# A change to a kernel

A Trainium2 kernel in raw Bass. Each change is traced through the code before it is run; then its result is given, and at the end why.

## The inputs

From the reference program:

~~~python
D_MODEL = 1024
BATCH = 1
SEQ = 2048
DEPTH = 1
CTX_LEN = 256
GRID_W = 64
W_LRU = D_MODEL // 2
W_POOL = D_MODEL // 4
W_CONF = D_MODEL // 4
W_MIX = W_LRU + W_POOL + W_CONF
LRU_HEADS = 8
LRU_HD = W_LRU // LRU_HEADS
LRU_CONV = 4
LRU_C = 8.0
POOL_WINDOWS = (2, 4, 8, 16)
POOL_GROUPS = len(POOL_WINDOWS)
POOL_GD = W_POOL // POOL_GROUPS
CONF_K = 31
IN_WIDTHS = (W_LRU, W_LRU, W_POOL, W_POOL, W_CONF, W_CONF, W_CONF)
N_IN = sum(IN_WIDTHS)
IN_SPLITS = tuple(int(v) for v in np.cumsum(IN_WIDTHS)[:-1])
EPS = 1e-6
LN_EPS = 1e-5
kernel_name = "hybrid_lru_pool_conformer_dit"
~~~

The reference program's inputs, by name, type and shape:

~~~text
x: float32 [1, 2048, 1024]
c: float32 [1, 1024]
ctx: float32 [1, 256, 1024]
c_ctx: float32 [1024]
w_mod: float32 [1, 1024, 3072]
b_mod: float32 [1, 3072]
g_pre: float32 [1, 1024]
w_in: float32 [1, 1024, 2304]
lru_conv_w: float32 [1, 4, 512]
lru_conv_b: float32 [1, 512]
lru_wa: float32 [1, 2, 8, 64, 64]
lru_ba: float32 [1, 2, 512]
lru_wx: float32 [1, 2, 8, 64, 64]
lru_bx: float32 [1, 2, 512]
lru_lambda: float32 [1, 2, 512]
pool_w: float32 [1, 4, 64, 64]
pool_scale: float32 [1, 256]
conf_dw: float32 [1, 31, 256]
conf_dw_b: float32 [1, 256]
conf_ln_g: float32 [1, 256]
conf_ln_b: float32 [1, 256]
conf_pw: float32 [1, 256, 256]
w_out: float32 [1, 1024, 1024]
g_post: float32 [1, 1024]
~~~

## The kernel

This version passes the check below. Parts that the changes do not touch are left out, as marked.

~~~python
import concourse.bass as bass
from concourse import mybir
from contextlib import ExitStack
P = 128
D = 1024
SEQ = 2048
CTX = 256
KD = D // P
CH = 512
NCH = SEQ // CH
TPC = CH // P
NT_IN = 18
V_LRU, G_LRU, V_POOL, G_POOL, V_CONF, GG_CONF, G_CONF = 0, 4, 8, 10, 12, 14, 16
# ... lines 14 to 62 stand in the diff
    ACT = mybir.ActivationFunctionType
    ALU = mybir.AluOpType
    es = ExitStack()
    with es:
        base = (nc.sbuf_base + 31) // 32 * 32
        end = nc.sbuf_usable_end
        def at(name, shape, off, dt=f32):
            return nc.alloc_sbuf_tensor_at(name, shape, dt, offset=off)
# ... lines 71 to 73 left out
            def take(self, name, shape, dt=f32):
                t = at(name, shape, self.off, dt)
                n = 4
                for v in shape[1:]:
                    n *= v
                self.off += (n + 31) // 32 * 32
                assert self.off <= self.limit, (name, self.off, self.limit)
                return t
        fixed = Area(base, end)
        x0 = fixed.off
        xTh = fixed.take("xTh", [P, KD, SEQ], f32r)
        xTl = fixed.take("xTl", [P, KD, SEQ], f32r)
# ... lines 86 to 102 stand in the diff
        fbuf = a2.take("fbuf", [P, 4, CH])
        ident = a2.take("ident", [P, P])
        mrow = a2.take("mrow", [2, 2 * D])
        a3 = Area(r0, end)
# ... lines 107 to 111 left out
        Ib = a3.take("Ib", [P, 2, CH])
        Ab = a3.take("Ab", [P, 2, CH])
        Qb = a3.take("Qb", [P, 2, CH])
# ... lines 115 to 122 stand in the diff
        lr = a4.take("lr", [P, 2, 2, CH])
        lsh = a4.take("lsh", [P, 2, CH], f32r)
        lsl = a4.take("lsl", [P, 2, CH], f32r)
        ly = a4.take("ly", [P, 2, CH])
# ... lines 127 to 131 left out
        pdh = a4.take("pdh", [P, CH], f32r)
        pdl = a4.take("pdl", [P, CH], f32r)
        py = a4.take("py", [P, CH])
# ... lines 135 to 144 stand in the diff
        z1 = a5.off
        zh = a5.take("zh", [P, 2, KD, CH], f32r)
        zl = a5.take("zl", [P, 2, KD, CH], f32r)
        zsize = 4 * KD * CH
        wg = [at("wg0", [P, KD, CH], z1 + zsize), at("wg1", [P, KD, CH], z1 + 3 * zsize)]
        ab = Area(w0, r0)
# ... lines 151 to 157 stand in the diff
        sqj = a6.take("sqj", [P, D])
        gbc = a6.take("gbc", [P, D])
# ... lines 160 to 174 left out
        def par_col(name, i=0, n=1):
            return prm[:, PAR[name] + i:PAR[name] + i + n]
        bank = [es.enter_context(nc.psum_tensor(f"bank{i}", [P, CH], f32)) for i in range(8)]
        pu = bank[0:2]
# ... lines 179 to 182 left out
        lmu, lvar, lpo, pmb = bank[2], bank[3], bank[4:6], bank[6:8]
        ob = [bank[2:4], bank[4:6], bank[6:8]]
        gob = bank[0:2]
        def sem(name):
            return es.enter_context(nc.semaphore(name))
        s_par, s_id, s_posc = sem("params_in"), sem("ident_ready"), sem("poscol_in")
        s_wm = [sem(f"wmod_in{m}") for m in range(8)]
        s_mrow, s_modT = sem("mod_rows"), sem("mod_turned")
        s_cs, s_mod, s_sc, s_kl = sem("silu_c"), sem("mod_psum"), sem("scales_ready"), sem("lru_consts")
        s_xin = [sem(f"x_in{g}") for g in range(NCH + 1)]
        s_pr, s_pad, s_pcd = sem("posrow_in"), sem("posrow_added"), sem("poscol_added")
        s_sqh, s_ssum, s_el = sem("squares_half"), sem("square_sums"), sem("exp_lam")
# ... lines 195 to 201 stand in the diff
        s_v, s_cv = [sem(f"v_in{b}") for b in range(2)], sem("convolved")
# ... lines 203 to 210 stand in the diff
        s_la, s_mu, s_zc, s_lsq, s_var = sem("ln_in"), sem("ln_mean"), sem("ln_centred"), sem("ln_squares"), sem("ln_var")
        s_lsd, s_lzn, s_lsi, s_lhi, s_llo = sem("ln_root"), sem("ln_normed"), sem("ln_silu"), sem("ln_hi"), sem("ln_lo")
        s_lpw, s_lye, s_lys = sem("conf_product"), sem("conf_y"), sem("conf_y_stored")
        s_pa = sem("pair_sums")
        s_pvi, s_psm, s_pd, s_pdh, s_pdl = sem("pool_in"), sem("pool_sums"), sem("pool_diff"), sem("pool_hi"), sem("pool_lo")
# ... lines 216 to 230 left out
        def group_cols(g):
            return (c3, c3 + CTX) if g == 0 else ((g - 1) * CH, g * CH)
        def rows(g, i, k0, k1):
            if g == 0:
# ... lines 235 to 240 stand in the diff
            return ap.rearrange("p (k j) -> p k j", j=P)
        def early_w(t):
            if t < 2:
                return wh[:, t], wl[:, t]
# ... lines 245 to 255 stand in the diff
            return (None, None) if s == 0 else (s - 1, NCH - s)
        def xc_piece(c):
            return xc[:, 0:CTX] if c is None or c == "ctx" else xc[:, CTX + c * CH:CTX + (c + 1) * CH]
# ... lines 259 to 287 left out
        def _(sp):
            sp.dma_start(prm[:], par).then_inc(s_par, 16)
            def load_rows(g):
                src = ctx if g == 0 else x[(g - 1) * CH:g * CH, :]
                for i in range(GROUPS[g][1]):
                    sp.dma_start(rows(g, i, 0, KD), src[i * P:(i + 1) * P, :].rearrange("p (k j) -> p k j", j=P)).then_inc(s_xin[g], 16)
            def load_pos(g):
                if g >= 2:
# ... lines 296 to 304 stand in the diff
            for m in range(8):
                sp.dma_start(wm[:, m], w_mod[m]).then_inc(s_wm[m], 16)
# ... lines 307 to 320 left out
            load_w(3)
            load_rows(4)
# ... lines 323 to 344 stand in the diff
                    sp.wait_ge(s_zl, n - 2)
                if c == 0 and k == 4:
                    sp.wait_ge(s_pys, 32)
                if c == 0 and k == 6:
                    sp.wait_ge(s_lys, 32)
# ... lines 350 to 359 left out
            for kind, n in TAIL:
# ... lines 361 to 375 left out
                    load_item(n + 3)
                if kind == "item" and n == 0:
# ... lines 378 to 385 stand in the diff
                    sp.dma_start(y_dram[4 + i, :, c * CH:(c + 1) * CH], pyo[:]).then_inc(s_pys, 16)
                if kind == "pw":
                    sp.wait_ge(s_lye, 2 * n + 2)
                    for i in range(2):
                        sp.dma_start(y_dram[6 + i, :, n * CH:(n + 1) * CH], ly[:, i, :]).then_inc(s_lys, 16)
# ... lines 391 to 410 left out
        def _(pool):
            g = nc.gpsimd
            def round_hi(dst, src):
                return g.tensor_scalar(dst, src, 1.0, 1.0, ALU.mult, ALU.mult)
# ... lines 415 to 432 left out
            first, second = range(0, KD // 2), range(KD // 2, KD)
# ... lines 434 to 442 left out
                    add_rows(gi + 2)
                hi_group(gi, second)
# ... lines 445 to 450 stand in the diff
                g.dma_start(gwr[:], gate_w[t]).then_inc(s_gw, 16)
            def load_v(p):
                t, j = divmod(p, NCH + 1)
# ... lines 454 to 459 left out
                else:
                    a, b = max(c * CH - 2, 0), min((c + 1) * CH + 1, SEQ)
                    U = unit_of(V_LRU + t, NCH - 1)
# ... lines 463 to 496 left out
            def add_y(q):
# ... lines 498 to 500 left out
                for d, c in enumerate(step_chunks(s)):
                    pool.wait_ge(s_st, 2 * q + d + 1)
                    yc = yrow[:, c * CH:(c + 1) * CH]
                    g.tensor_tensor(out=yc, in0=yc, in1=Qb[:, d, :], op=ALU.add).then_inc(s_ya, 1)
# ... lines 505 to 531 stand in the diff
            load_v(1)
            gate_w_hi(0)
# ... lines 534 to 536 left out
            done_w = 5
            for q in range(STEPS):
# ... lines 539 to 548 left out
                    load_gate_w(t + 1)
                    load_v(after)
# ... lines 551 to 583 stand in the diff
                if n:
                    pool.wait_ge(s_pd, n)
                U = unit_of(V_POOL + i, NCH - 1)
                for back in (0, 1):
                    pool.wait_ge(s_us[(U - back) % 2], 16 * ((U - back) // 2 + 1))
                a, b = max(c * CH - PH, 0), min((c + 1) * CH + PH, SEQ)
                off = a - (c * CH - PH)
# ... lines 591 to 594 left out
                g.dma_start(pv[:, off:off + b - a], u_dram[V_POOL + i, :, a:b]).then_inc(s_pvi, 16)
# ... lines 596 to 602 stand in the diff
                pool.wait_ge(s_pool, zero_waits(n))
                pool.wait_ge(s_pvi, 16 * (n + 1))
                h = slice(64, 128)
                g.tensor_tensor(out=pa[:, 0:W2 - 1], in0=pv[:, 0:W2 - 1], in1=pv[:, 1:W2], op=ALU.add).then_inc(s_pa, 1)
# ... lines 607 to 620 left out
            def z_hi(n):
# ... lines 622 to 627 left out
                round_hi(zh[:, c % 2, k, :], yb[:, n % 3, :]).then_inc(s_zh, 1)
# ... lines 629 to 635 stand in the diff
                    pool_sums(2 * n)
# ... lines 637 to 658 left out
        def _(act):
            a = nc.scalar
            act.wait_ge(s_par, 16)
            a.activation(cs, par_col("c", 0, 16), ACT.Silu).then_inc(s_cs, 1)
            a.activation(lt[:, 0:8], par_col("lam", 0, 8), ACT.Abs).then_inc(s_el, 1)
# ... lines 664 to 675 stand in the diff
                    if gi == 0:
                        if i == 0:
                            act.wait_ge(s_xin[0], 16 * (CTX // P))
# ... lines 679 to 693 left out
            def modulate(gi, ks=range(KD)):
                n = GROUPS[gi][1] * P
                so = mo + (16 if gi == 0 else 0)
                for k in ks:
# ... lines 698 to 702 left out
                    a.activation(fbuf[:, idx % 4, 0:n], tp[idx % 4][:, 0:n], ACT.Identity,
                                 scale=col(so + k), bias=col(so + 8 + k)).then_inc(s_f, 1)
            def evac(U):
# ... lines 706 to 713 stand in the diff
                act.wait_ge(s_pg, q + 1)
                for d in range(2):
                    r = gr[q % 2][d][:, 0:n]
                    a.activation(r, r, ACT.Sigmoid, bias=par_col("lru_ba", 4 * d + t)).then_inc(s_sig, 1)
                for d in range(2):
                    if q:
                        act.wait_ge(s_st, 2 * (q - 1) + d + 1)
                    a.activation(Ib[:, d, 0:n], gi_[d][:, 0:n], ACT.Sigmoid,
                                 bias=par_col("lru_bx", 4 * d + t)).then_inc(s_sig, 1)
# ... lines 723 to 734 left out
            def roots(q):
                s = q % (NCH + 1)
                n = CTX if s == 0 else CH
                for d in range(2):
# ... lines 739 to 751 stand in the diff
            root(0)
            w_hi(1)
# ... lines 754 to 767 left out
            for gi in range(1, NCH + 1):
# ... lines 769 to 776 left out
                if gi == NCH:
# ... lines 778 to 793 stand in the diff
                    n += 1
                decays(q)
                while n < min(first + 2, upto):
# ... lines 797 to 819 left out
            def ln_swish(m):
                for i in range(2):
                    act.wait_ge(s_lzn, 2 * m + i + 1)
                    z = lr[:, m % 2, i, :]
                    a.activation(z, z, ACT.Silu, scale=par_col("ln_g", i),
                                 bias=par_col("ln_b", i)).then_inc(s_lsi, 1)
            def conf_evac(m):
                for i in range(2):
# ... lines 828 to 834 stand in the diff
                    act.wait_ge(s_pu, N_CU + len(UNITS))
                a.activation(woh[:, k, :], wor[:, k % 2, :], ACT.Copy).then_inc(s_woh, 1)
# ... lines 837 to 872 left out
        def _(dve):
            v = nc.vector
            chain = [0]
            def link(ins):
                chain[0] += 1
                ins.then_inc(s_dve, 1)
                dve.wait_ge(s_dve, chain[0])
            def stt(out, in0, sc, in1, op0, op1):
                return v.scalar_tensor_tensor(out=out, in0=in0, scalar=sc, in1=in1, op0=op0, op1=op1)
# ... lines 882 to 896 left out
            link(v.tensor_scalar(kp, sr, 8.0, None, ALU.mult))
            link(v.tensor_scalar(k2, sr, -16.0, None, ALU.mult))
            v.tensor_scalar(kn, sr, -8.0, None, ALU.mult).then_inc(s_kl, 1)
# ... lines 900 to 906 stand in the diff
                for i in range(TPC):
                    r = rows(gi, i, KD // 2, KD)
                    v.tensor_tensor(out=r, in0=r, in1=slices(posc[:]), op=ALU.add).then_inc(s_pcd, 1)
# ... lines 910 to 981 left out
                link(v.tensor_scalar(dst, vb[:, 0:n], w[0], par_col("conv_b", t), ALU.mult, ALU.add))
# ... lines 983 to 992 left out
            def scans(q):
                t, s = divmod(q, NCH + 1)
                n = CTX if s == 0 else CH
                for d, c in enumerate(step_chunks(s)):
# ... lines 997 to 1006 left out
                    A, B, O = Ab[:, d, 0:n], I, o
                    if d:
                        A, B, O = A[:, ::-1], B[:, ::-1], o[:, ::-1]
                    ins = v.tensor_tensor_scan(out=O, data0=A, data1=B, initial=0.0 if s == 0 else carry[:, d:d + 1],
                                               op0=ALU.mult, op1=ALU.add)
                    if s == NCH:
                        ins.then_inc(s_st, 1)
                    else:
                        link(ins)
# ... lines 1016 to 1044 stand in the diff
            for q in range(STEPS):
                t, s = divmod(q, NCH + 1)
                here, after = (NCH + 1) * t, (NCH + 1) * (t + 1)
                if s == 0:
                    conv(here + 2)
# ... lines 1050 to 1072 stand in the diff
                    dve.wait_ge(s_psm, n // 2 + 1)
                else:
                    W2, up, add = CH + 2 * PH, slice(64, 128), ALU.add
# ... lines 1076 to 1166 left out
        def _(pe):
            mm = nc.tensor.matmul
            def mm3(out, wh_, wl_, xh_, xl_, first, last):
                mm(out, wh_, xh_, start=first, stop=False)
                mm(out, wh_, xl_, start=False, stop=False)
                return mm(out, wl_, xh_, start=False, stop=last)
# ... lines 1173 to 1186 left out
            def transposes(gi, ks=range(KD)):
# ... lines 1188 to 1190 left out
                for k in ks:
# ... lines 1192 to 1194 left out
                    for i in range(GROUPS[gi][1]):
                        ins = nc.tensor.transpose(tp[idx % 4][:, i * P:(i + 1) * P],
                                                  rows(gi, i, k, k + 1)[:, 0, :], ident[:])
                    ins.then_inc(s_tp, 1)
            def project(U, h, l, xh, xl, n):
                if U >= 2:
                    pe.wait_ge(s_ev, U - 1)
                for k in range(KD):
                    ins = mm3(pu[U % 2][:, 0:n], h[:, k, :], l[:, k, :], xh[:, k], xl[:, k], k == 0, k == KD - 1)
# ... lines 1204 to 1209 stand in the diff
                cols = slice(c * CH, (c + 1) * CH)
                project(N_CU + n, wh[:, o % 2], wl[:, o % 2], xTh[:, :, cols], xTl[:, :, cols], CH)
# ... lines 1212 to 1237 left out
            for gi in range(1, NCH + 1):
                if gi < NCH:
                    transposes(gi + 1, first)
                unit(2 * gi - 2)
                if gi < NCH:
# ... lines 1243 to 1249 stand in the diff
                    q += 1
            assert q == STEPS
            for kind, n in TAIL:
                if kind == "unit":
# ... lines 1254 to 1260 stand in the diff
                        pe.wait_ge(s_st, 2 * STEPS)
                    for i in range(2):
                        ins = mm(lmu[:], onesk[:], la[:, i, :], start=(i == 0), stop=(i == 1))
                    ins.then_inc(s_mu, 1)
                if kind == "var":
# ... lines 1266 to 1268 left out
                    for i in range(2):
                        ins = mm(lvar[:], onesk[:], lq[:, i, :], start=(i == 0), stop=(i == 1))
                    ins.then_inc(s_var, 1)
                if kind == "pw":
                    pe.wait_ge(s_twl, 2)
                    pe.wait_ge(s_llo, 2 * n + 2)
                    if n:
# ... lines 1276 to 1282 stand in the diff
                    i, c = POOL_JOBS[n]
                    pe.wait_ge(s_twl, 2)
# ... lines 1285 to 1316 left out
        return np.concatenate([np.sin(ang), np.cos(ang)], axis=-1).astype(np.float32)
    row = enc(np.arange(SEQ) // 64).reshape(NCH, TPC, P, D // 2).transpose(0, 2, 1, 3)
    return np.ascontiguousarray(row), enc(np.arange(P) % 64)
def pool_edges():
    import numpy as np
    e = np.ones((P, 2, 2, PH), np.float32)
    for i, h, w in ((0, 0, 2), (0, 1, 4), (1, 0, 8), (1, 1, 16)):
        for t in range(PH):
            e[64 * h:64 * h + 64, i, 0, t] = w / min(w, t + w // 2)
# ... lines 1326 to 1331 stand in the diff
    from concourse import mybir as mb
    from concourse.bass_utils import run_bass_kernel_spmd
    a = {k: np.asarray(v) for k, v in inputs.items()}
    def cols(v):
        return v.reshape(-1, P).T
    c2 = np.stack([a["c"][0].reshape(KD, P), a["c_ctx"].reshape(KD, P)], axis=1).reshape(2 * KD, P).T
    par = np.concatenate([
# ... lines 1339 to 1345 stand in the diff
    pw = a["pool_w"][0].reshape(2, 2, 64, 64).transpose(1, 2, 0, 3)
    cw = a["conf_pw"][0].reshape(2, P, 2, P).transpose(1, 0, 2, 3).reshape(P, 4, P)
    pos_row, pos_col = position_tables()
    arrays = {
        "x": a["x"][0], "ctx": a["ctx"][0], "par": par,
# ... lines 1351 to 1357 stand in the diff
    f32 = mb.dt.float32
    feed, args = {}, []
    for name, v in arrays.items():
# ... lines 1361 to 1367 stand in the diff
    r = run_bass_kernel_spmd(nc, [feed], core_ids=[0])
    return r.results[0]["out_0"].reshape(1, SEQ, D)
~~~

## The check

Each version is built for the chip and then run in the instruction-level simulator with its race detector on. The run must end, and the outputs must be finite and agree with the reference within bounds. A version can fail by a data race, a semaphore race, a deadlock, NaN or inf, wrong values, a read of memory that it has not written, or a refusal by the build. The simulator fills memory that was never written with NaN and refuses most reads of bytes that still belong to an earlier tile.

## Change 1, to the kernel above

~~~diff
--- before.py
+++ after.py
@@ -14,49 +14,55 @@
 N_LRU = 4
 CONF_K = 31
 HALO = CONF_K // 2
+PHASES = 8
+NPH = SEQ // PHASES
+GROUP_CH = P // PHASES
+N_CONV = 256 // GROUP_CH
+REACH = (HALO + PHASES - 1) // PHASES
+SHIFTS = 2 * REACH + 1
 PH = 8
 EPS = 1e-6
 LN_EPS = 1e-5
 PAR = {}
 _n = 0
 for _name, _w in (("c", 16), ("b_mod", 16), ("g_pre", 8), ("lru_ba", 8), ("lru_bx", 8), ("lam", 8),
-                  ("conv_w", 16), ("conv_b", 4), ("pool_scale", 2), ("conf_dw", 2 * CONF_K),
-                  ("conf_dw_b", 2), ("ln_g", 2), ("ln_b", 2), ("pool_edge", 32)):
+                  ("conv_w", 16), ("conv_b", 4), ("pool_scale", 2), ("conf_dw_b", N_CONV),
+                  ("ln_g", 2), ("ln_b", 2), ("pool_edge", 32)):
     PAR[_name] = _n
     _n += _w
 N_PAR = _n
 ORDER = [0, 1, 12, 14, 13, 15, 2, 3, 8, 9, 4, 5, 6, 7, 10, 11, 16, 17]
-UNITS = [(o, c) for c in range(NCH) for o in (0, 1)] + [(o, c) for o in range(2, NT_IN) for c in range(NCH)]
+PROJECTIONS = [(o, c) for c in range(NCH) for o in (0, 1)] + [(o, c) for o in range(2, NT_IN) for c in range(NCH)]
 N_CU = N_LRU
+CONV_FROM = 18
+def unit_list():
+    units, convs = [], 0
+    for n, (o, c) in enumerate(PROJECTIONS):
+        units.append((o, c))
+        if n >= CONV_FROM and (n - CONV_FROM) % 2 == 0 and convs < N_CONV:
+            units.append(("conv", convs))
+            convs += 1
+    return units
+UNITS = unit_list()
+CONV_AT = [UNITS.index(("conv", g)) for g in range(N_CONV)]
+PROJ_AT = [UNITS.index(u) for u in PROJECTIONS]
+CONV_TILES = (V_CONF, V_CONF + 1, GG_CONF, GG_CONF + 1)
 def unit_of(tile, chunk):
     return N_CU + UNITS.index((ORDER.index(tile), chunk))
 STEPS = N_LRU * (NCH + 1)
 PIECES = ["ctx", 1, 0, NCH - 1, 2]
 LAST_PIECE = [0, 3, 4, 4, 4]
 LAST_USE = [0, 3, NCH, NCH, 3]
-CONF_FIRST = 3
-GATES_AFTER = [8 + 2 * min(q, CONF_FIRST) + 27 * max(q - CONF_FIRST, 0) // 10 for q in range(STEPS)]
-CONF_JOBS = [(i, c) for i in (0, 1) for c in range(NCH)]
-TAPS_IN_STEP = [13, 14, 18, 16, 13]
-def tap_plan():
-    taps = [(j, k) for j in range(len(CONF_JOBS)) for k in range(CONF_K)]
-    plan = [[] for _ in range(STEPS)]
-    for q in range(CONF_FIRST, STEPS):
-        n = TAPS_IN_STEP[q % (NCH + 1)] if q + 1 < STEPS else len(taps)
-        plan[q], taps = taps[:n], taps[n:]
-    first = [min(q for q in range(STEPS) if (j, 0) in plan[q]) for j in range(len(CONF_JOBS))]
-    last = [max(q for q in range(STEPS) if (j, CONF_K - 1) in plan[q]) for j in range(len(CONF_JOBS))]
-    return plan, first, last
-TAPS_BEHIND = 5
+GATES_AFTER = [PROJ_AT[8 + 23 * q // 10] for q in range(STEPS)]
+STEP_END = GATES_AFTER[1:] + [GATES_AFTER[-1] + 1]
+def convs_in_step(q, lead):
+    return [g for g in range(N_CONV) if GATES_AFTER[q] <= CONV_AT[g] - lead < STEP_END[q]]
 SIDE_BEHIND = ("mu", "pmm", "pw", "pool")
 SIDE_PIECES = 2
-TAP_PLAN, JOB_FIRST, JOB_LAST = tap_plan()
-JOB_LOAD = [CONF_FIRST - 1, CONF_FIRST] + [JOB_LAST[j - 2] + 1 for j in range(2, len(CONF_JOBS))]
-assert all(l < f for l, f in zip(JOB_LOAD, JOB_FIRST))
 def splits_before(q):
     t, s = divmod(q, NCH + 1)
     return (2 * NCH + 1) * t + (2 * s - 1 if s else 0)
-def mixer_kernel(nc, x, ctx, par, w_mod, b_gate, g_post, w_in, gate_w, pool_w, conf_pw, w_out,
+def mixer_kernel(nc, x, ctx, par, w_mod, b_gate, g_post, w_in, gate_w, pool_w, conv_dw, conf_pw, w_out,
                  pos_row, pos_col, u_dram, uc_dram, cv_dram, y_dram, out):
     f32 = mybir.dt.float32
     f32r = mybir.dt.float32r
@@ -86,17 +92,18 @@
         w0 = fixed.off
         wh = fixed.take("wh", [P, 2, KD, P], f32r)
         wl = fixed.take("wl", [P, 2, KD, P], f32r)
-        wraw = fixed.take("wraw", [P, KD, P])
         ustage = fixed.take("ustage", [P, 2, CH])
         prm = fixed.take("prm", [P, N_PAR])
         sml = fixed.take("sml", [P, 128])
         r0 = fixed.off
         wm = at("wm", [P, 8, KD, 256], x0)
         xg = at("xg", [P, KD, SEQ], x0 + 4 * KD * SEQ)
+        wraw = at("wraw", [P, 2, KD, P], w0 + 4 * 2 * KD * P)
         c3 = (NCH - 1) * CH
         a2 = Area(r0, end)
         cbuf = a2.take("cbuf", [P, CTX // P, KD, P])
         hcl = a2.take("hcl", [P, KD, CTX], f32r)
+        ewraw = at("ewraw", [P, 2, KD, P], a2.off)
         ewl = a2.take("ewl", [P, 2, KD, P], f32r)
         posr = a2.take("posr", [P, TPC, CH])
         posc = a2.take("posc", [P, CH])
@@ -115,8 +122,13 @@
         gwh = a3.take("gwh", [P, 4, P], f32r)
         gwl = a3.take("gwl", [P, 4, P], f32r)
         gwr = a3.take("gwr", [P, 4, 64])
-        czb = a3.take("czb", [P, 2, CH + 2 * HALO])
-        cgb = a3.take("cgb", [P, 2, CH + 2 * HALO])
+        cwh = a3.take("cvwh", [P, SHIFTS, P], f32r)
+        cwraw = at("cvwraw", [P, SHIFTS, P], a3.off)
+        cwl = a3.take("cvwl", [P, SHIFTS, P], f32r)
+        cg = at("cvg", [P, 2, NPH + 2 * REACH], a3.off)
+        czh = a3.take("cvzh", [P, 2, NPH + 2 * REACH], f32r)
+        cz = at("cvz", [P, 2, NPH + 2 * REACH], a3.off)
+        czl = a3.take("cvzl", [P, 2, NPH + 2 * REACH], f32r)
         a4 = Area(r0, end)
         la = a4.take("la", [P, 2, CH])
         lq = a4.take("lq", [P, 2, CH])
@@ -135,10 +147,11 @@
         pwr = a4.take("pwr", [P, 2, P])
         pwh = a4.take("pwh", [P, 2, P], f32r)
         pwl = a4.take("pwl", [P, 2, P], f32r)
-        cwr = a4.take("cwr", [P, 4, P])
-        cwh = a4.take("cwh", [P, 4, P], f32r)
-        cwl = a4.take("cwl", [P, 4, P], f32r)
+        pcwr = a4.take("pcwr", [P, 4, P])
+        pcwh = a4.take("pcwh", [P, 4, P], f32r)
+        pcwl = a4.take("pcwl", [P, 4, P], f32r)
         onesk = a4.take("onesk", [P, P])
+        crep = a4.take("crep", [P, KD, P])
         a5 = Area(x0, w0)
         woh = a5.take("woh", [P, KD, D], f32r)
         wol = a5.take("wol", [P, KD, D], f32r)
@@ -151,7 +164,6 @@
         wor = ab.take("wor", [P, 2, D])
         yb = ab.take("yb", [P, 3, CH])
         gb = ab.take("gb", [P, 3, CH])
-        crep = ab.take("crep", [P, KD, P])
         a6 = Area(r0, end)
         xres = a6.take("xres", [P, 2, D])
         tout = a6.take("tout", [P, 2, D])
@@ -195,7 +207,7 @@
         s_oss = sem("out_square_sum")
         s_sq, s_sd, s_xh = sem("squares"), sem("rms_root"), sem("xhat_ready")
         s_tp, s_f, s_hh, s_hl = sem("transposed"), sem("modulated"), sem("hT_hi"), sem("hT_lo")
-        s_wr, s_whi, s_wlo = sem("w_raw_in"), sem("w_hi"), sem("w_lo")
+        s_wr, s_whi, s_wlo = [sem(f"w_raw_in{b}") for b in range(2)], sem("w_hi"), sem("w_lo")
         s_pu, s_ev = sem("unit_done"), sem("unit_evacuated")
         s_us = [sem(f"u_stored{b}") for b in range(2)]
         s_gz, s_gw, s_gwh, s_gwl = sem("gatew_zeroed"), sem("gatew_in"), sem("gatew_hi"), sem("gatew_lo")
@@ -203,8 +215,10 @@
         s_sh, s_sl, s_pg, s_sig = sem("split_hi"), sem("split_lo"), sem("gates_done"), sem("sigmoids")
         s_aq, s_exp, s_m2, s_rt = sem("a_and_q"), sem("tanhs"), sem("one_minus_a2"), sem("roots")
         s_ix, s_st, s_ya, s_ys = sem("gated_input"), sem("scan_done"), sem("y_added"), sem("y_stored")
-        s_cgs, s_ct = sem("conf_sigmoid"), sem("conf_taps")
-        s_cl, s_cst = [sem(f"conf_in{b}") for b in range(2)], [sem(f"conf_stored{b}") for b in range(2)]
+        s_czero, s_cgs, s_cz = sem("conf_zeroed"), sem("conf_sigmoid"), sem("conf_glu")
+        s_czh, s_czl = sem("conf_z_hi"), sem("conf_z_lo")
+        s_cl = [sem(f"conf_in{b}") for b in range(2)]
+        s_cwr, s_cwhi, s_cwlo = sem("convw_in"), sem("convw_hi"), sem("convw_lo")
         s_dve = sem("dve_chain")
         s_pool = sem("pool_chain")
         s_tw, s_twz, s_twh, s_twl = sem("tailw_in"), sem("tailw_zero"), sem("tailw_hi"), sem("tailw_lo")
@@ -235,6 +249,10 @@
                 return cbuf[:, i, k0:k1, :]
             a = (g - 1) * CH + i * P
             return xg[:, k0:k1, a:a + P]
+        def phases(ap, n):
+            return ap.rearrange("p (j n) -> p j n", n=n)
+        def by_phase(ap):
+            return ap.rearrange("p (n j) -> p j n", j=PHASES)
         def low_place(g, k):
             return hcl[:, k, :] if g == 0 else xTl[:, k, (g - 1) * CH:g * CH]
         def slices(ap):
@@ -245,11 +263,13 @@
             a = c3 + CTX + (t - 2) * P
             return xTh[:, :, a:a + P], ewl[:, t - 2]
         W_JOBS = [(t, early_w(t)) for t in range(4)] + [(ORDER[o], (wh[:, o % 2], wl[:, o % 2])) for o in range(2, NT_IN)]
+        def w_raw(w):
+            return ewraw[:, w - 2] if w in (2, 3) else wraw[:, w % 2]
+        LAST_OF = [max(n for n, (oo, c) in enumerate(UNITS) if oo == o) for o in range(NT_IN)]
         def w_slot_free(w):
             if w < 4:
                 return 0
-            o = w - 2 - 2
-            return N_CU + max(n for n, (oo, c) in enumerate(UNITS) if oo == o) + 1
+            return N_CU + LAST_OF[w - 4] + 1
         def w_job_of(o):
             return o if o < 2 else o + 2
         def step_chunks(s):
@@ -296,9 +316,11 @@
                     sp.wait_ge(s_pad, TPC * (g - 1))
                 sp.dma_start(posr[:], pos_row[g - 1]).then_inc(s_pr, 16)
             def load_w(w):
-                if w >= 1:
-                    sp.wait_ge(s_wlo, w)
-                sp.dma_start(wraw[:], w_in[W_JOBS[w][0]]).then_inc(s_wr, 16)
+                if w >= 2:
+                    sp.wait_ge(s_wlo, w - 1)
+                if w_slot_free(w):
+                    sp.wait_ge(s_pu, w_slot_free(w))
+                sp.dma_start(w_raw(w), w_in[W_JOBS[w][0]]).then_inc(s_wr[w % 2], 16)
             def store_out(n):
                 sp.wait_ge(s_of, n + 1)
                 sp.dma_start(out[n * P:(n + 1) * P, :], tout[:, n % 2, :]).then_inc(s_out[n % 2], 16)
@@ -323,22 +345,49 @@
             load_pos(3)
             def store_u(U):
                 sp.wait_ge(s_ev, U + 1)
+                o, c = UNITS[U - N_CU] if U >= N_CU else (None, None)
                 if U < N_CU:
-                    dst, n = uc_dram[U], CTX
+                    dst, src = uc_dram[U], ustage[:, U % 2, 0:CTX]
+                elif o == "conv":
+                    dst, src = cv_dram[c], ustage[:, U % 2, 0:NPH]
+                elif ORDER[o] in CONV_TILES:
+                    dst = phases(u_dram[ORDER[o]], NPH)[:, :, c * CH // PHASES:(c + 1) * CH // PHASES]
+                    src = phases(ustage[:, U % 2, :], CH // PHASES)
                 else:
-                    o, c = UNITS[U - N_CU]
-                    dst, n = u_dram[ORDER[o], :, c * CH:(c + 1) * CH], CH
-                sp.dma_start(dst, ustage[:, U % 2, 0:n]).then_inc(s_us[U % 2], 16)
+                    dst, src = u_dram[ORDER[o], :, c * CH:(c + 1) * CH], ustage[:, U % 2, :]
+                sp.dma_start(dst, src).then_inc(s_us[U % 2], 16)
+            def load_conv_w(j):
+                if j:
+                    sp.wait_ge(s_pu, N_CU + CONV_AT[j - 1] + 1)
+                sp.dma_start(cwraw[:], conv_dw[j]).then_inc(s_cwr, 16)
+            def load_conv_z(j):
+                if j < 2:
+                    sp.wait_ge(s_czero, 2)
+                else:
+                    sp.wait_ge(s_pu, N_CU + CONV_AT[j - 2] + 1)
+                half, rows_ = divmod(j, P // GROUP_CH)
+                for tile, dst in ((V_CONF + half, cz), (GG_CONF + half, cg)):
+                    for c in range(NCH):
+                        U = unit_of(tile, c)
+                        sp.wait_ge(s_us[U % 2], 16 * (U // 2 + 1))
+                    src = u_dram[tile, rows_ * GROUP_CH:(rows_ + 1) * GROUP_CH, :].rearrange("c (j n) -> (c j) n", n=NPH)
+                    sp.dma_start(dst[:, j % 2, REACH:REACH + NPH], src).then_inc(s_cl[j % 2], 16)
+            def after_unit(n):
+                for o in range(2, NT_IN):
+                    if n == LAST_OF[o - 2]:
+                        load_w(o + 2)
+                for j in range(N_CONV):
+                    if n == (CONV_AT[j - 2] if j >= 2 else CONV_AT[0] - 3 + j):
+                        load_conv_z(j)
+                    if n == (CONV_AT[j - 1] if j else CONV_AT[0] - 3):
+                        load_conv_w(j)
             for U in range(N_CU):
                 store_u(U)
             for n in range(GATES_AFTER[-1] + 1):
                 if n == 0:
                     load_pos(4)
-                if n == 3:
-                    load_w(4)
                 store_u(N_CU + n)
-                if n % 4 == 2 and n >= 6:
-                    load_w((n + 2) // 4 + 3)
+                after_unit(n)
             def load_item(n):
                 c, k = ITEMS[n]
                 if n >= 3:
@@ -378,8 +427,7 @@
                     load_wg(1)
                 if kind == "unit":
                     store_u(N_CU + n)
-                    if n % 4 == 2 and (n + 2) // 4 + 3 < len(W_JOBS):
-                        load_w((n + 2) // 4 + 3)
+                    after_unit(n)
                 if kind == "pmm":
                     i, c = POOL_JOBS[n]
                     sp.wait_ge(s_pye, n + 1)
@@ -445,6 +493,8 @@
             pool.wait_ge(s_hl, 8 * (NCH + 1))
             g.memset(gwh[:].bitcast(f32), 0.0).then_inc(s_gz, 1)
             g.memset(gwl[:].bitcast(f32), 0.0).then_inc(s_gz, 1)
+            g.memset(cz[:], 0.0).then_inc(s_czero, 1)
+            g.memset(cg[:], 0.0).then_inc(s_czero, 1)
             def load_gate_w(t):
                 if t:
                     pool.wait_ge(s_gwl, 2 * t)
@@ -505,27 +555,17 @@
                 pool.wait_ge(s_ya, 4 * t + 2 * (s - 3) + 2)
                 for c in step_chunks(s):
                     g.dma_start(y_dram[t, :, c * CH:(c + 1) * CH], yrow[:, c * CH:(c + 1) * CH]).then_inc(s_ys, 16)
-            def load_conf(j):
-                i, c = CONF_JOBS[j]
-                cz, cg = czb[:, j % 2, :], cgb[:, j % 2, :]
-                if j >= 2:
-                    pool.wait_ge(s_cst[j % 2], 16 * (j // 2))
-                for tile in (V_CONF + i, GG_CONF + i):
-                    U = unit_of(tile, min(c + 1, NCH - 1))
-                    for back in (0, 1):
-                        pool.wait_ge(s_us[(U - back) % 2], 16 * ((U - back) // 2 + 1))
-                a, b = max(c * CH - HALO, 0), min((c + 1) * CH + HALO, SEQ)
-                off = a - (c * CH - HALO)
-                g.dma_start(cz[:, off:off + b - a], u_dram[V_CONF + i, :, a:b]).then_inc(s_cl[j % 2], 16)
-                g.dma_start(cg[:, off:off + b - a], u_dram[GG_CONF + i, :, a:b]).then_inc(s_cl[j % 2], 16)
-            def store_conf(j):
-                i, c = CONF_JOBS[j]
-                pool.wait_ge(s_ct, j + 1)
-                g.dma_start(cv_dram[i, :, c * CH:(c + 1) * CH], cgb[:, j % 2, 0:CH]).then_inc(s_cst[j % 2], 16)
+            def conv_z_hi(j):
+                pool.wait_ge(s_cz, j + 1)
+                mid = slice(REACH, REACH + NPH)
+                round_hi(czh[:, j % 2, mid], cz[:, j % 2, mid]).then_inc(s_czh, 1)
+            def conv_w_lo(j):
+                pool.wait_ge(s_cwhi, j + 1)
+                g.tensor_tensor(out=cwl[:], in0=cwraw[:], in1=cwh[:].bitcast(f32), op=ALU.subtract).then_inc(s_cwlo, 1)
             def w_lo(w):
                 pool.wait_ge(s_whi, w + 1)
                 h, l = W_JOBS[w][1]
-                g.tensor_tensor(out=l, in0=wraw[:], in1=h.bitcast(f32), op=ALU.subtract).then_inc(s_wlo, 1)
+                g.tensor_tensor(out=l, in0=w_raw(w), in1=h.bitcast(f32), op=ALU.subtract).then_inc(s_wlo, 1)
             load_gate_w(0)
             load_v(0)
             w_lo(4)
@@ -551,33 +591,29 @@
                 if s == NCH and more:
                     load_v(after + 2)
                 gated_input(q)
-                upto = GATES_AFTER[q + 1] if q + 1 < STEPS else GATES_AFTER[-1] + 1
-                while done_w < len(W_JOBS) and 4 * (done_w - 3) < upto:
+                for j in convs_in_step(q, 4):
+                    conv_z_hi(j)
+                while done_w < len(W_JOBS) and LAST_OF[done_w - 4] + 1 < STEP_END[q]:
                     w_lo(done_w)
                     done_w += 1
+                for j in convs_in_step(q, 2):
+                    conv_w_lo(j)
                 if s == 3 and more:
                     load_v(after + 1)
-                for j in range(len(CONF_JOBS)):
-                    if JOB_LOAD[j] == q:
-                        load_conf(j)
                 add_y(q)
                 if s == NCH and more:
                     load_v(after + 3)
-                for j in range(len(CONF_JOBS)):
-                    if JOB_LAST[j] == q:
-                        store_conf(j)
             pool.wait_ge(s_ys, 64 * N_LRU)
-            for b in range(2):
-                pool.wait_ge(s_cst[b], 16 * len(CONF_JOBS) // 2)
+            pool.wait_ge(s_pu, N_CU + CONV_AT[-1] + 1)
             g.memset(pwr[:], 0.0).then_inc(s_twz, 1)
             g.memset(onesk[:], 1.0 / 256.0).then_inc(s_twz, 1)
             pool.wait_ge(s_twz, 1)
             for h in range(2):
                 g.dma_start(pwr[64 * h:64 * h + 64, :, 64 * h:64 * h + 64], pool_w[h]).then_inc(s_tw, 16)
-            g.dma_start(cwr[:], conf_pw).then_inc(s_tw, 16)
+            g.dma_start(pcwr[:], conf_pw).then_inc(s_tw, 16)
             pool.wait_ge(s_tw, 48)
             round_hi(pwh[:], pwr[:]).then_inc(s_twh, 1)
-            round_hi(cwh[:], cwr[:]).then_inc(s_twh, 1)
+            round_hi(pcwh[:], pcwr[:]).then_inc(s_twh, 1)
             W2 = CH + 2 * PH
             def load_pool(n):
                 i, c = POOL_JOBS[n]
@@ -596,7 +632,13 @@
             def load_ln(n):
                 if n:
                     pool.wait_ge(s_zc, 2 * n)
-                g.dma_start(la[:], cv_dram[:, :, n * CH:(n + 1) * CH].rearrange("i p n -> p i n")).then_inc(s_la, 16)
+                else:
+                    for U in range(N_CU + CONV_AT[-1] - 1, N_CU + CONV_AT[-1] + 1):
+                        pool.wait_ge(s_us[U % 2], 16 * (U // 2 + 1))
+                part = slice(n * CH // PHASES, (n + 1) * CH // PHASES)
+                for i in range(2):
+                    src = cv_dram[8 * i:8 * i + 8].rearrange("g (c j) n -> (g c) j n", j=PHASES)
+                    g.dma_start(phases(la[:, i, :], CH // PHASES), src[:, :, part]).then_inc(s_la, 16)
             def zero_waits(n):
                 return sum((c == 0) + (c == NCH - 1) for i, c in POOL_JOBS[:n + 1])
             def pool_sums(n):
@@ -629,7 +671,7 @@
             load_ln(0)
             load_pool(0)
             for kind, n in TAIL:
-                if kind == "unit" and n % 4 == 0 and done_w < len(W_JOBS):
+                if kind == "unit" and done_w < len(W_JOBS) and n == LAST_OF[done_w - 4] + 1:
                     w_lo(done_w)
                     done_w += 1
                 if kind == "mu":
@@ -664,12 +706,12 @@
             act.wait_ge(s_el, 1)
             a.activation(lt[:, 8:16], lt[:, 0:8], ACT.Exp, scale=-1.0).then_inc(s_el, 1)
             def w_hi(w):
-                act.wait_ge(s_wr, 16 * (w + 1))
+                act.wait_ge(s_wr[w % 2], 16 * (w // 2 + 1))
                 if w_slot_free(w):
                     act.wait_ge(s_pu, w_slot_free(w))
                 if w in (2, 3):
                     act.wait_ge(s_mod, 8)
-                a.activation(W_JOBS[w][1][0], wraw[:], ACT.Copy).then_inc(s_whi, 1)
+                a.activation(W_JOBS[w][1][0], w_raw(w), ACT.Copy).then_inc(s_whi, 1)
             def squares(gi):
                 for i in range(GROUPS[gi][1]):
                     T = tiles_before(gi) + i
@@ -706,8 +748,17 @@
                 act.wait_ge(s_pu, U + 1)
                 if U >= 2:
                     act.wait_ge(s_us[U % 2], 16 * (U // 2))
-                n = CTX if U < N_CU else CH
-                a.activation(ustage[:, U % 2, 0:n], pu[U % 2][:, 0:n], ACT.Copy).then_inc(s_ev, 1)
+                o, c = UNITS[U - N_CU] if U >= N_CU else (None, None)
+                if U < N_CU:
+                    ins = a.activation(ustage[:, U % 2, 0:CTX], pu[U % 2][:, 0:CTX], ACT.Copy)
+                elif o == "conv":
+                    ins = a.activation(ustage[:, U % 2, 0:NPH], pu[U % 2][:, 0:NPH], ACT.Identity,
+                                       bias=par_col("conf_dw_b", c))
+                elif ORDER[o] in CONV_TILES:
+                    ins = a.activation(phases(ustage[:, U % 2, :], CH // PHASES), by_phase(pu[U % 2][:]), ACT.Copy)
+                else:
+                    ins = a.activation(ustage[:, U % 2, :], pu[U % 2][:], ACT.Copy)
+                ins.then_inc(s_ev, 1)
             def sigmoids(q):
                 t, s = divmod(q, NCH + 1)
                 n = CTX if s == 0 else CH
@@ -739,13 +790,15 @@
                     act.wait_ge(s_m2, 2 * q + d + 1)
                     r = gr[q % 2][d][:, 0:n]
                     a.activation(r, r, ACT.Sqrt).then_inc(s_rt, 1)
-            def conf_sigmoid(j):
-                i, c = CONF_JOBS[j]
-                lo = HALO if c == 0 else 0
-                hi = CH + HALO if c == NCH - 1 else CH + 2 * HALO
+            def conv_sigmoid(j):
                 act.wait_ge(s_cl[j % 2], 32 * (j // 2 + 1))
-                cg = cgb[:, j % 2, :]
-                a.activation(cg[:, lo:hi], cg[:, lo:hi], ACT.Sigmoid).then_inc(s_cgs, 1)
+                x_ = cg[:, j % 2, REACH:REACH + NPH]
+                a.activation(x_, x_, ACT.Sigmoid).then_inc(s_cgs, 1)
+            def conv_w_hi(j):
+                act.wait_ge(s_cwr, 16 * (j + 1))
+                if j:
+                    act.wait_ge(s_pu, N_CU + CONV_AT[j - 1] + 1)
+                a.activation(cwh[:], cwraw[:], ACT.Copy).then_inc(s_cwhi, 1)
             first, second = range(0, KD // 2), range(KD // 2, KD)
             w_hi(0)
             squares(0)
@@ -778,16 +831,19 @@
                     w_hi(4)
                 evac(N_CU + 2 * gi - 1)
             def unit_side(n):
-                if n % 4 == 0 and n // 4 + 3 < len(W_JOBS):
-                    w_hi(n // 4 + 3)
+                for o in range(2, NT_IN):
+                    if n == LAST_OF[o - 2] + 1:
+                        w_hi(o + 2)
+                for j in range(N_CONV):
+                    if n == CONV_AT[j] - 4:
+                        conv_sigmoid(j)
+                    if n == CONV_AT[j] - 1:
+                        conv_w_hi(j)
                 evac(N_CU + n)
             n = 8
             for q in range(STEPS):
                 sigmoids(q)
-                for j in range(len(CONF_JOBS)):
-                    if JOB_LOAD[j] + 1 == q:
-                        conf_sigmoid(j)
-                upto = GATES_AFTER[q + 1] if q + 1 < STEPS else GATES_AFTER[-1] + 1
+                upto = STEP_END[q]
                 first = n
                 while n < min(first + 1, upto):
                     unit_side(n)
@@ -828,7 +884,8 @@
                     act.wait_ge(s_lpw, 2 * m + i + 1)
                     if m and i == 0:
                         act.wait_ge(s_lys, 32 * m)
-                    a.activation(ly[:, i, :], lpo[i][:], ACT.Copy).then_inc(s_lye, 1)
+                    a.activation(ly[:, i, :].rearrange("p (n j) -> p n j", j=PHASES),
+                                 lpo[i][:].rearrange("p (j n) -> p n j", j=PHASES), ACT.Copy).then_inc(s_lye, 1)
             def out_weights_hi(k):
                 act.wait_ge(s_wor[k % 2], 16 * (k // 2 + 1))
                 if k == 0:
@@ -900,7 +957,7 @@
             def w_lo(w):
                 dve.wait_ge(s_whi, w + 1)
                 h, l = W_JOBS[w][1]
-                v.tensor_tensor(out=l, in0=wraw[:], in1=h.bitcast(f32), op=ALU.subtract).then_inc(s_wlo, 1)
+                v.tensor_tensor(out=l, in0=w_raw(w), in1=h.bitcast(f32), op=ALU.subtract).then_inc(s_wlo, 1)
             def add_cols(gi):
                 dve.wait_ge(s_xin[gi], 16 * TPC)
                 dve.wait_ge(s_posc, 16)
@@ -1016,29 +1073,16 @@
                         last = o[:, 0:1] if d else o[:, n - 1:n]
                         v.tensor_copy(carry[:, d:d + 1], last).then_inc(s_st, 1)
                         dve.wait_ge(s_st, 2 * q + d + 1)
-            def glu(j):
-                i, c = CONF_JOBS[j]
-                lo = HALO if c == 0 else 0
-                hi = CH + HALO if c == NCH - 1 else CH + 2 * HALO
+            def conv_glu(j):
                 dve.wait_ge(s_cgs, j + 1)
-                cz, cg = czb[:, j % 2, :], cgb[:, j % 2, :]
-                link(v.tensor_tensor(out=cz[:, lo:hi], in0=cz[:, lo:hi], in1=cg[:, lo:hi], op=ALU.mult))
-                if c == 0:
-                    link(v.memset(cz[:, 0:HALO], 0.0))
-                if c == NCH - 1:
-                    link(v.memset(cz[:, CH + HALO:], 0.0))
-            def tap(j, k):
-                if k == 0:
-                    glu(j)
-                i, c = CONF_JOBS[j]
-                cz, acc = czb[:, j % 2, :], cgb[:, j % 2, 0:CH]
-                w = par_col("conf_dw", CONF_K * i + k)
-                if k == 0:
-                    link(v.tensor_scalar(acc, cz[:, 0:CH], w, par_col("conf_dw_b", i), ALU.mult, ALU.add))
-                elif k < CONF_K - 1:
-                    link(stt(acc, cz[:, k:k + CH], w, acc, ALU.mult, ALU.add))
-                else:
-                    stt(acc, cz[:, k:k + CH], w, acc, ALU.mult, ALU.add).then_inc(s_ct, 1)
+                mid = slice(REACH, REACH + NPH)
+                v.tensor_tensor(out=cz[:, j % 2, mid], in0=cz[:, j % 2, mid], in1=cg[:, j % 2, mid],
+                                op=ALU.mult).then_inc(s_cz, 1)
+            def conv_z_lo(j):
+                dve.wait_ge(s_czh, j + 1)
+                mid = slice(REACH, REACH + NPH)
+                v.tensor_tensor(out=czl[:, j % 2, mid], in0=cz[:, j % 2, mid], in1=czh[:, j % 2, mid].bitcast(f32),
+                                op=ALU.subtract).then_inc(s_czl, 1)
             conv(0)
             gate_w_lo(0)
             conv(1)
@@ -1050,23 +1094,21 @@
                     conv(here + 3)
                 if s == 1:
                     conv(here + 4)
-                behind = min(TAPS_BEHIND, len(TAP_PLAN[q]))
-                ahead = len(TAP_PLAN[q]) - behind
-                for j, k in TAP_PLAN[q][:ahead]:
-                    tap(j, k)
                 if s == NCH and t + 1 < N_LRU:
                     gate_w_lo(t + 1)
                 one_minus_a2(q)
-                for j, k in TAP_PLAN[q][ahead:]:
-                    tap(j, k)
+                for j in convs_in_step(q, 4):
+                    conv_glu(j)
                 scans(q)
+                for j in convs_in_step(q, 4):
+                    conv_z_lo(j)
                 if s == NCH - 1 and t + 1 < N_LRU:
                     conv(after)
                 if s == NCH and t + 1 < N_LRU:
                     conv(after + 1)
             dve.wait_ge(s_twh, 2)
             v.tensor_tensor(out=pwl[:], in0=pwr[:], in1=pwh[:].bitcast(f32), op=ALU.subtract).then_inc(s_twl, 1)
-            v.tensor_tensor(out=cwl[:], in0=cwr[:], in1=cwh[:].bitcast(f32), op=ALU.subtract).then_inc(s_twl, 1)
+            v.tensor_tensor(out=pcwl[:], in0=pcwr[:], in1=pcwh[:].bitcast(f32), op=ALU.subtract).then_inc(s_twl, 1)
             def pool_diff(n):
                 i, c = POOL_JOBS[n]
                 if i == 0:
@@ -1204,6 +1246,16 @@
                 ins.then_inc(s_pu, 1)
             def unit(n):
                 o, c = UNITS[n]
+                if o == "conv":
+                    U = N_CU + n
+                    pe.wait_ge(s_cwlo, c + 1)
+                    pe.wait_ge(s_czl, c + 1)
+                    pe.wait_ge(s_ev, U - 1)
+                    for m in range(SHIFTS):
+                        ins = mm3(pu[U % 2][:, 0:NPH], cwh[:, m, :], cwl[:, m, :], czh[:, c % 2, m:m + NPH],
+                                  czl[:, c % 2, m:m + NPH], m == 0, m == SHIFTS - 1)
+                    ins.then_inc(s_pu, 1)
+                    return
                 w = w_job_of(o)
                 pe.wait_ge(s_wlo, w + 1)
                 pe.wait_ge(s_hl, 8 * (c + 2))
@@ -1243,7 +1295,7 @@
                     transposes(gi + 1, second)
                 unit(2 * gi - 1)
             q = 0
-            for n in range(8, GATES_AFTER[-1] + 1):
+            for n in range(2 * NCH, GATES_AFTER[-1] + 1):
                 unit(n)
                 if q < STEPS and GATES_AFTER[q] == n:
                     gates(q)
@@ -1254,7 +1306,7 @@
                     unit(n)
                 if kind == "mu":
                     pe.wait_ge(s_twz, 2)
-                    pe.wait_ge(s_la, 16 * (n + 1))
+                    pe.wait_ge(s_la, 32 * (n + 1))
                     if n:
                         pe.wait_ge(s_zc, 2 * n)
                     else:
@@ -1276,7 +1328,7 @@
                         pe.wait_ge(s_lye, 2 * n)
                     for m in range(2):
                         for k in range(2):
-                            ins = mm3(lpo[m][:], cwh[:, 2 * k + m, :], cwl[:, 2 * k + m, :], lsh[:, k, :], lsl[:, k, :],
+                            ins = mm3(lpo[m][:], pcwh[:, 2 * k + m, :], pcwl[:, 2 * k + m, :], lsh[:, k, :], lsl[:, k, :],
                                       k == 0, k == 1)
                         ins.then_inc(s_lpw, 1)
                 if kind == "pmm":
@@ -1326,6 +1378,18 @@
             back = PH - t
             e[64 * h:64 * h + 64, i, 1, t] = w / min(w, back + w // 2)
     return e.reshape(P, 32)
+def banded(w):
+    import numpy as np
+    out = np.zeros((N_CONV, GROUP_CH, PHASES, SHIFTS, GROUP_CH, PHASES), w.dtype)
+    grouped = w.reshape(CONF_K, N_CONV, GROUP_CH)
+    for m in range(SHIFTS):
+        for j in range(PHASES):
+            for i in range(PHASES):
+                k = PHASES * (m - REACH) + j - i + HALO
+                if 0 <= k < CONF_K:
+                    for c in range(GROUP_CH):
+                        out[:, c, j, m, c, i] = grouped[k, :, c]
+    return out.reshape(N_CONV, P, SHIFTS, P)
 def kernel(**inputs):
     import numpy as np
     import concourse.bacc as bacc
@@ -1339,7 +1403,7 @@
         c2, cols(a["b_mod"][0, :2 * D]), cols(a["g_pre"][0]), cols(a["lru_ba"][0]), cols(a["lru_bx"][0]),
         cols(a["lru_lambda"][0]), cols(a["lru_conv_w"][0].reshape(4, N_LRU, P).transpose(1, 0, 2)),
         cols(a["lru_conv_b"][0]), cols(a["pool_scale"][0]),
-        cols(a["conf_dw"][0].reshape(CONF_K, 2, P).transpose(1, 0, 2)), cols(a["conf_dw_b"][0]),
+        np.repeat(a["conf_dw_b"][0].reshape(N_CONV, GROUP_CH), PHASES, axis=1).T,
         cols(a["conf_ln_g"][0]), cols(a["conf_ln_b"][0]), pool_edges()], axis=1)
     gw = np.stack([a["lru_wa"][0], a["lru_wx"][0]], axis=1)
     gw = gw.reshape(2, 2, N_LRU, 2, 64, 64).transpose(2, 3, 4, 0, 1, 5).reshape(N_LRU, P, 4, 64)
@@ -1351,7 +1415,7 @@
         "w_mod": a["w_mod"][0].reshape(KD, P, 12, 256).transpose(2, 1, 0, 3),
         "b_gate": a["b_mod"][0, 2 * D:], "g_post": a["g_post"][0],
         "w_in": a["w_in"][0].reshape(KD, P, NT_IN, P).transpose(2, 1, 0, 3),
-        "gate_w": gw, "pool_w": pw, "conf_pw": cw, "w_out": a["w_out"][0],
+        "gate_w": gw, "pool_w": pw, "conv_dw": banded(a["conf_dw"][0]), "conf_pw": cw, "w_out": a["w_out"][0],
         "pos_row": pos_row, "pos_col": pos_col,
     }
     nc = bacc.Bacc("TRN2", target_bir_lowering=False, num_devices=1)
@@ -1361,7 +1425,7 @@
         v = np.ascontiguousarray(v)
         feed[f"in_{name}"] = v
         args.append(nc.dram_tensor(f"in_{name}", v.shape, mb.dt.from_np(v.dtype), kind="ExternalInput").ap())
-    for name, shape in (("u", (NT_IN, P, SEQ)), ("uc", (N_LRU, P, CTX)), ("cv", (2, P, SEQ)), ("y", (KD, P, SEQ))):
+    for name, shape in (("u", (NT_IN, P, SEQ)), ("uc", (N_LRU, P, CTX)), ("cv", (N_CONV, P, NPH)), ("y", (KD, P, SEQ))):
         args.append(nc.dram_tensor(f"scratch_{name}", shape, f32, kind="Internal").ap())
     args.append(nc.dram_tensor("out_0", (SEQ, D), f32, kind="ExternalOutput").ap())
     mixer_kernel(nc, *args)
~~~

### Trace

**Step 1, hunks in order.**
- Constants: PHASES 8, NPH 256, GROUP_CH 16, N_CONV 16, REACH 2, SHIFTS 5. `UNITS` gains 16 conv entries, and `GATES_AFTER`/`STEP_END` are redone.
- SBUF: `wraw` lies on `wl`, `ewraw` on `ewl`, `cwraw` on `cwl`, `cg` on `czh`, `cz` on `czl`. `crep` moves from `ab` to `a4`.
- Semaphores: `s_wr` becomes two; `s_czero`, `s_cz`, `s_czh`, `s_czl`, `s_cwr`, `s_cwhi`, `s_cwlo` are new; `s_cst` and `s_ct` go.
- SP: `load_w`, `store_u`, `load_conv_w`, `load_conv_z`, `after_unit`.
- Pool: memsets, `conv_z_hi`, `conv_w_lo`, `load_ln` (two DMAs).
- ACT: `w_hi`, `evac`, `conv_sigmoid`, `conv_w_hi`, permuted `ly`.
- DVE: `conv_glu`, `conv_z_lo`. PE: conv branch in `unit`, on banks 0 and 1.
- Host: `banded`, bias columns, `cv` shape.

**Step 2, unit indices.** Projections 0..18 keep indices 0..18. Conv 0 is at 19, then 22, and so on, so `CONV_AT[j]` = 19+3j and the last is 64. There are 88 units. `GATES_AFTER` is 8, 10, 12, 14, 17, 20, 23, 27, 30, 33, 38, 41, 44, 47, 51, 54, 57, 62, 65, 67, and the last `STEP_END` is 68.

**Step 3, space.** `fixed` loses `wraw` (4096 bytes) and 48 `prm` columns (192), so r0 falls by 4288. `a3` swaps 2×4336 bytes for 2×2560+2×2080 = 9280, a growth of about 600. `a4` grows by 4096. Every area at r0 ends no later than before. `ab` now holds 8192+6144+6144 = 20480 bytes, which is exactly wh, wl and ustage.

**Step 4, does `gb` now trample `ustage`?** `gb` slots 1 and 2 lie on `ustage`, where `crep` lay before. The first `load_item` must then follow the last `u` stores as well as the last PE read. Its waits are in left-out lines. It stays a risk that the printed lines neither close nor show broken. The new `crep` writer is likewise unprinted.

**Step 5, raw weights in place.** `wraw[:, w % 2]` and `wl[:, o % 2]` with o = w−2 share parity, so `w_lo` subtracts over its own input element for element. `ewraw[:, w - 2]` matches `ewl[:, t - 2]`. Can the DMA overwrite a slot PE still reads? For w=4, `w_slot_free` is 4+6+1 = 11, and SP waits `s_pu` 11. For w=5 it is 12. Both close. `load_w(4)` waits only for `s_wlo` 3, while DVE makes the early increments and Pool makes job 4's. Could Pool overtake DVE's job 3? `s_pu` 11 lies behind the context units, which cannot finish before all four early jobs, so the counts stay ordered. On `s_wr[w % 2]`, load w follows `s_wlo` ≥ w−1, so job w−2 has consumed its count.

**Step 6, does `w_hi` meet its load?** `load_w(4)` is issued after `store_u` of unit 6; ACT's `w_hi(4)` precedes the evacuation of unit 7. The evacuation of unit 6 is in unprinted lines, and PE runs `unit(2*gi-2)` well ahead, which fits. `w_hi(5)` is at n=8 with its load after unit 7; `w_hi(6)` at 12 after 11. Pool's main loop reaches job 15 (63 < 68), and job 16 comes at tail unit 68, which `n == LAST_OF[...] + 1` selects.

**Step 7, halo bytes.** PE reads `czh[:, c % 2, m:m + NPH]` for m = 0..4, columns 0..259, while loads and rounding write only 2..257. Who writes 0, 1, 258 and 259? `memset(cg)` covers czh and `memset(cz)` covers czl, and no later write touches those columns. `load_conv_z(0)` and `(1)` wait `s_czero` 2, and each leads to the first conv of its slot through `s_cl`.

**Step 8, conv buffers.** For slot j%2, load j≥2 waits `s_pu` for conv j−2. DVE multiplies in cz, Pool rounds over cg after `s_cz`, and DVE subtracts in place after `s_czh`. `load_conv_w(j)` waits for conv j−1; `conv_w_hi` waits for `s_cwr` and the same `s_pu`. PE waits `s_cwlo` and `s_czl`, and `s_ev` for its bank. Each read follows its write.

**Step 9, DRAM data.** `load_conv_z(0)` comes after unit 16; its tiles are units 8..15 and it waits on all eight `s_us` counts. For conv 8 the load is at unit 37, and tiles 13 and 15 end at unit 26. One store per parity is in flight, because `evac` waits the previous one, so partial DMA increments cannot fill a count.

**Step 10, a cycle between Pool and ACT?** Pool in step q runs `conv_z_hi` (lead 4) before `conv_w_lo` (lead 2). `conv_z_hi(j)` needs ACT at unit CONV_AT[j]−4, which is past conv j−2 at CONV_AT[j]−6, whose `conv_w_lo` belongs to index CONV_AT[j]−8. A hang needs both −8 and −4 in one step: length 5 starting at 2 mod 3. The length-5 steps are [33,38) and [57,62), both starting at 0 mod 3. No cycle here.

**Step 11, a wait into the next step.** `conv_w_lo(j)` at index CONV_AT−2 waits for `conv_w_hi` at CONV_AT−1. When a step ends at 27, 30, 33, 51, 54 or 57, that is ACT's first unit of step q+1, after `sigmoids(q+1)`. That needs `scans(q)`, fed by `gated_input(q)`, which Pool has already run, and `gates(q+1)`, whose split operands must already exist. The place of Pool's splits is left out. The double `gr[q % 2]` suggests they run a step ahead; if they do not, this hangs.

**Step 12, `load_v(after)` for tile 2.** `load_v(after + 1)` needs projection 27, unit 32, which lies in step 8 = [30,33). Conv 4 at 31 has its lead indices 27 and 29 in step 7. ACT reaches 32 without Pool's step 8 work, provided the call is in step 8.

**Step 13, arithmetic.** Input time 8(n+m−2)+j minus output time 8n+i, plus 15, is `banded`'s k. Offsets −15..15 fit five shifts. Partition c·8+j matches `"c (j n) -> (c j) n"`, and the repeated bias matches. `by_phase` puts time c·512+8n+j at j·256+64c+n. `load_ln` merges g stride 32768 with c stride 2048 × 16, so channels are in order. The permuted `ly` restores time order from the bank.

**Step 14, tail.** `load_ln` adds 32 and PE waits `32 * (n + 1)`. `load_ln(0)` waits both parities up to unit 64. Conv buffers under a4 are covered by `pool.wait_ge(s_pu, N_CU + CONV_AT[-1] + 1)`, which replaces the `s_cst` waits. PE's conv writes 256 fp32 columns, inside one bank, as the Trainium skill's PSUM page requires, with one start flag per group.

**Step 15, weighing.** No printed line gives a certain fault. The riskiest new read is the halo of `czh`/`czl`, whose bytes the aliased memsets write, ordered by `s_czero`. What remains are the unprinted first `load_item` waits over `ustage` (a race) and the split order in Step 11 (a hang). The forecast is a pass.

Verdict before the run: it passes the check (chance of passing: 75 in 100).

### Result

The version deadlocked.

~~~text
DeadlockException: Deadlock detected!
simulate(): machine quiescent with 44 timeline(s) still parked — deadlock:
  core 0 I-1044: parked on SemWait { wait: SyncWait { sync_type: semaphore, id: 165, ant_name: Some("conf_glu"), wait_mode: sem_ge_imm, wait_value: Some(1), wait_reg: None }, receive_overhead_ns: 35 }
  core 0 I-2103: parked on SemWait { wait: SyncWait { sync_type: semaphore, id: 168, ant_name: Some("conf_in0"), wait_mode: sem_ge_imm, wait_value: Some(32), wait_reg: None }, receive_overhead_ns: 8 }
  core 0 I-216: parked on SemWait { wait: SyncWait { sync_type: semaphore, id: 141, ant_name: Some("unit_evacuated"), wait_mode: sem_ge_imm, wait_value: Some(20), wait_reg: None }, receive_overhead_ns: 0 }
  core 0 I-3416: parked on SemWait { wait: SyncWait { sync_type: semaphore, id: 164, ant_name: Some("conf_sigmoid"), wait_mode: sem_ge_imm, wait_value: Some(1), wait_reg: None }, receive_overhead_ns: 7 }
  core 0 I-5387: parked on SemWait { wait: SyncWait { sync_type: semaphore, id: 141, ant_name: Some("unit_evacuated"), wait_mode: sem_ge_imm, wait_value: Some(20), wait_reg: None }, receive_overhead_ns: 29 }
[cut]
~~~

## Why change 1 failed

Another version passed the same check. Against the failing version:

~~~diff
--- before.py
+++ after.py
@@ -34,7 +34,7 @@
 ORDER = [0, 1, 12, 14, 13, 15, 2, 3, 8, 9, 4, 5, 6, 7, 10, 11, 16, 17]
 PROJECTIONS = [(o, c) for c in range(NCH) for o in (0, 1)] + [(o, c) for o in range(2, NT_IN) for c in range(NCH)]
 N_CU = N_LRU
-CONV_FROM = 18
+CONV_FROM = 20
 def unit_list():
     units, convs = [], 0
     for n, (o, c) in enumerate(PROJECTIONS):
@@ -377,7 +377,7 @@
                     if n == LAST_OF[o - 2]:
                         load_w(o + 2)
                 for j in range(N_CONV):
-                    if n == (CONV_AT[j - 2] if j >= 2 else CONV_AT[0] - 3 + j):
+                    if n == (CONV_AT[j - 2] if j >= 2 else CONV_AT[0] - 6 + j):
                         load_conv_z(j)
                     if n == (CONV_AT[j - 1] if j else CONV_AT[0] - 3):
                         load_conv_w(j)
@@ -493,8 +493,8 @@
             pool.wait_ge(s_hl, 8 * (NCH + 1))
             g.memset(gwh[:].bitcast(f32), 0.0).then_inc(s_gz, 1)
             g.memset(gwl[:].bitcast(f32), 0.0).then_inc(s_gz, 1)
-            g.memset(cz[:], 0.0).then_inc(s_czero, 1)
-            g.memset(cg[:], 0.0).then_inc(s_czero, 1)
+            g.memset(czl[:].bitcast(f32), 0.0).then_inc(s_czero, 1)
+            g.memset(czh[:].bitcast(f32), 0.0).then_inc(s_czero, 1)
             def load_gate_w(t):
                 if t:
                     pool.wait_ge(s_gwl, 2 * t)
~~~

The cause is a cycle between ACT and SP. `CONV_AT[0]` is 19. `unit_side(15)` meets `n == CONV_AT[j] - 4` and runs `conv_sigmoid(0)` before `evac(N_CU + 15)`. It waits for `s_cl[0]` at 32, which is I-2103 on `conf_in0`.

SP issues `load_conv_z(0)` only at n = `CONV_AT[0] - 3 + j` = 16, after `store_u(19)` and `store_u(20)`. `store_u(19)` waits `s_ev` ≥ 20, but ACT has made only 19 evacuations. The two parked waits for `unit_evacuated` 20 are likely this one and PE's `project` for U = 21. DVE waits for `conf_sigmoid` 1 and Pool for `conf_glu` 1 behind it.

The repair needs both numbers. With `CONV_FROM = 20`, `CONV_AT[0]` is 21, the load comes after n = 15 and the sigmoid before the evacuation of 17. `CONV_FROM = 20` alone would leave the load after unit 18, behind the sigmoid before the evacuation of 17, and `- 6` alone would put the load at 13, where SP would wait for its own store of unit 15 (neither was run). This cures the order. The memset hunk writes the same bytes through `czl` and `czh` and plays no part in the deadlock.

The rule comes from the code and message: each in-order stream waits for something the other issues later. A chip would hang too (not run); the Trainium skill's page on debugging hangs names unsatisfiable semaphore waits as a cause.

The trace in hindsight. Step 9 is where the cycle was missed. It says "`load_conv_z(0)` comes after unit 16" and checks only whether the tiles were stored. Step 10 places ACT's sigmoid "at unit CONV_AT[j]−4", which is 15 for j = 0, but reasons only from conv j−2, which jobs 0 and 1 do not have. Nobody set 16 beside 15. Step 6 made exactly this comparison for `w_hi` and its load, and Step 8's "Each read follows its write" assumed it for the conv inputs.

The printed `CONV_AT[0] - 3 + j`, `n == CONV_AT[j] - 4`, and `evac` placed after the sigmoid decide the case. Job 1 was safe: load after 17, sigmoid before 18. Job 2 was too: 19 against 21.

Step 15's "No printed line gives a certain fault" is therefore false. The suspicions of Steps 4 and 11 are not this fault; the lines of Step 4 are unchanged in the passing version, whose check raised neither.

To carry over. When a load is issued inside one engine's unit loop and consumed at an offset inside another's, compute both unit numbers for the first jobs with their special case, and check that the load's own waits need no evacuation or store that comes after the consumer.
